# Rescheduling of the router's rank and slot matmuls, the first expert rows and the overflow bookkeeping in a block kernel with retention and hierarchical MoE

A Trainium2 kernel in raw Bass, reviewed for correctness before it was run.

## The reference

~~~python
import math
import jax, jax.numpy as jnp
from jax import lax
import numpy as np
D_MODEL = 1024
BATCH = 1
SEQ = 128
DEPTH = 1
DEC_BATCH = 1
DEC_SEQ = 512
PAST_LEN = 128
GRID_W = 64
CONV_W = 512
CONV_K = 3
RET_HEADS = 4
RET_DK = 128
RET_DV = 128
RET_W = RET_HEADS * RET_DV
MIX_W = CONV_W + RET_W
IN_COLS = 3 * CONV_W + 2 * RET_HEADS * RET_DK + 2 * RET_W
CHUNK = 128
N_GROUPS = 4
EXPERTS_PER_GROUP = 8
N_EXPERTS = N_GROUPS * EXPERTS_PER_GROUP
TOP_K_INNER = 2
D_EXPERT = 256
ROPE_BASE = 10000.0
EPS = 1e-6
kernel_name = "hybrid_conv_retention_hmoe_diffusion_step"
def rmsnorm(x, g):
    xf = x.astype(jnp.float32)
    r = xf * lax.rsqrt(jnp.mean(xf * xf, axis=-1, keepdims=True) + EPS)
    return (r * g.astype(jnp.float32)).astype(x.dtype)
def modulation(cvec, w, b, dtype):
    h = jax.nn.silu(cvec.astype(jnp.float32)) @ w.astype(jnp.float32) + b.astype(jnp.float32)
    h = h.reshape(cvec.shape[0], 1, 6 * D_MODEL).astype(dtype)
    return jnp.split(h, 6, axis=-1)
def conv3(u, w):
    pad = [(0, 0)] * (u.ndim - 2) + [(1, 1), (0, 0)]
    up = jnp.pad(u, pad)
    return w[0] * up[..., :-2, :] + w[1] * up[..., 1:-1, :] + w[2] * up[..., 2:, :]
def grid_rope(L):
    pos = jnp.arange(L)
    row = (pos // GRID_W).astype(jnp.float32)
    col = (pos % GRID_W).astype(jnp.float32)
    n_pairs = RET_DK // 4
    freqs = ROPE_BASE ** (-(jnp.arange(n_pairs, dtype=jnp.float32) * 2.0 / (RET_DK // 2)))
    ang = jnp.concatenate([row[:, None] * freqs, col[:, None] * freqs], axis=-1)
    return jnp.cos(ang), jnp.sin(ang)
def apply_rope(x, cos, sin):
    xe = x[..., 0::2]
    xo = x[..., 1::2]
    return jnp.stack([xe * cos - xo * sin, xe * sin + xo * cos], axis=-1).reshape(x.shape)
def retention_chunked(q, k, v, log_gamma, s0):
    Bsz, H, L, dk = q.shape
    dv = v.shape[-1]
    n = L // CHUNK
    def to_chunks(t):
        return jnp.moveaxis(t.reshape(Bsz, H, n, CHUNK, t.shape[-1]), 2, 0)
    qs, ks, vs = to_chunks(q), to_chunks(k), to_chunks(v)
    idx = jnp.arange(CHUNK, dtype=jnp.float32)
    diff = idx[:, None] - idx[None, :]
    causal = diff >= 0
    lg = log_gamma[:, None, None]
    decay_mask = jnp.where(causal, jnp.exp(jnp.where(causal, diff, 0.0) * lg), 0.0)
    q_decay = jnp.exp((idx + 1.0)[None, :] * log_gamma[:, None])[..., None]
    k_decay = jnp.exp((CHUNK - 1.0 - idx)[None, :] * log_gamma[:, None])[..., None]
    chunk_decay = jnp.exp(CHUNK * log_gamma)[:, None, None]
    def step(S, inp):
        qc, kc, vc = inp
        scores = jnp.einsum('bhid,bhjd->bhij', qc, kc) * decay_mask
        inner = jnp.einsum('bhij,bhje->bhie', scores, vc)
        cross = jnp.einsum('bhid,bhde->bhie', qc * q_decay, S)
        S_new = S * chunk_decay + jnp.einsum('bhjd,bhje->bhde', kc * k_decay, vc)
        return S_new, inner + cross
    S_final, out = lax.scan(step, s0, (qs, ks, vs))
    out = jnp.moveaxis(out, 0, 2).reshape(Bsz, H, L, dv)
    return out, S_final
def mixer(xn, w_in, conv_w, w_out, a_fwd, a_bwd, s_f0, s_b0, is_grid):
    Bsz, L, _ = xn.shape
    proj = xn @ w_in
    qk_w = RET_HEADS * RET_DK
    cuts = [CONV_W, 2 * CONV_W, 3 * CONV_W, 3 * CONV_W + qk_w, 3 * CONV_W + 2 * qk_w, 3 * CONV_W + 2 * qk_w + RET_W]
    gb, gc, h, q, k, v, g = jnp.split(proj, cuts, axis=-1)
    u = gc * h
    if is_grid:
        rows = L // GRID_W
        conv = conv3(u.reshape(Bsz, rows, GRID_W, CONV_W), conv_w).reshape(Bsz, L, CONV_W)
    else:
        conv = conv3(u, conv_w)
    y_conv = gb * conv
    def heads(t, d):
        return t.reshape(Bsz, L, RET_HEADS, d).transpose(0, 2, 1, 3).astype(jnp.float32)
    qh = heads(q, RET_DK)
    kh = heads(k, RET_DK) * (RET_DK ** -0.5)
    vh = heads(v, RET_DV)
    if is_grid:
        cos, sin = grid_rope(L)
        qh = apply_rope(qh, cos, sin)
        kh = apply_rope(kh, cos, sin)
    lg_f = jnp.log1p(-jnp.exp(a_fwd.astype(jnp.float32)))
    lg_b = jnp.log1p(-jnp.exp(a_bwd.astype(jnp.float32)))
    o_f, s_f = retention_chunked(qh, kh, vh, lg_f, s_f0.astype(jnp.float32))
    flip = lambda t: jnp.flip(t, axis=2)
    o_b, s_b = retention_chunked(flip(qh), flip(kh), flip(vh), lg_b, s_b0.astype(jnp.float32))
    o = o_f + flip(o_b)
    o = o * lax.rsqrt(jnp.mean(o * o, axis=-1, keepdims=True) + EPS)
    o = o.transpose(0, 2, 1, 3).reshape(Bsz, L, RET_W).astype(xn.dtype)
    y_ret = jax.nn.silu(g) * o
    out = jnp.concatenate([y_conv, y_ret], axis=-1) @ w_out
    return out, s_f, s_b
def hier_moe(xn, w_rg, b_rg, w_re, b_re, w1, w3, w2):
    Bsz, L, D = xn.shape
    t = xn.reshape(-1, D)
    T = t.shape[0]
    lg_group = (t @ w_rg).astype(jnp.float32) + b_rg.astype(jnp.float32)
    p_group = jax.nn.softmax(lg_group, axis=-1)
    gidx = jnp.argmax(lg_group, axis=-1)
    p_sel = jnp.take_along_axis(p_group, gidx[:, None], axis=-1)[:, 0]
    lg_exp = ((t @ w_re).astype(jnp.float32) + b_re.astype(jnp.float32)).reshape(T, N_GROUPS, EXPERTS_PER_GROUP)
    lg_in = jnp.take_along_axis(lg_exp, gidx[:, None, None], axis=1)[:, 0]
    topv, topi = lax.top_k(lg_in, TOP_K_INNER)
    w_sel = jax.nn.softmax(topv, axis=-1) * p_sel[:, None]
    eidx = gidx[:, None] * EXPERTS_PER_GROUP + topi
    gates = jnp.sum(jax.nn.one_hot(eidx, N_EXPERTS, dtype=jnp.float32) * w_sel[..., None], axis=1)
    gates = gates.astype(t.dtype)
    def expert_step(acc, inp):
        w1e, w3e, w2e, ge = inp
        hid = jax.nn.silu(t @ w1e) * (t @ w3e)
        return acc + ge[:, None] * (hid @ w2e), None
    acc, _ = lax.scan(expert_step, jnp.zeros_like(t), (w1, w3, w2, gates.T))
    return acc.reshape(Bsz, L, D)
def block(x, mod, s_f0, s_b0, is_grid, p):
    (norm_mix_g, norm_ffn_g, w_in, conv_w, a_fwd, a_bwd, w_out,
     w_rg, b_rg, w_re, b_re, w1, w3, w2) = p
    sh1, sc1, g1, sh2, sc2, g2 = mod
    xn = rmsnorm(x, norm_mix_g) * (1 + sc1) + sh1
    m, s_f, s_b = mixer(xn, w_in, conv_w, w_out, a_fwd, a_bwd, s_f0, s_b0, is_grid)
    x = x + g1 * m
    xn = rmsnorm(x, norm_ffn_g) * (1 + sc2) + sh2
    x = x + g2 * hier_moe(xn, w_rg, b_rg, w_re, b_re, w1, w3, w2)
    return x, s_f, s_b
def setup_inputs(seed: int = 0) -> dict:
    key = jax.random.key(seed)
    ks = jax.random.split(key, 24)
    f32 = jnp.float32
    nrm = lambda k, shape, s: jax.random.normal(k, shape, f32) * s
    base_decay = jnp.linspace(math.log(1.0 / 32.0), math.log(1.0 / 512.0), RET_HEADS, dtype=f32)
    st_shape = (DEC_BATCH, DEPTH, RET_HEADS, RET_DK, RET_DV)
    return {
        "x_prompt": nrm(ks[0], (BATCH, SEQ, D_MODEL), 1.0),
        "x_sample": nrm(ks[1], (DEC_BATCH, DEC_SEQ, D_MODEL), 1.0),
        "state_ret_fwd": nrm(ks[2], st_shape, 0.5),
        "state_ret_bwd": nrm(ks[3], st_shape, 0.5),
        "c": nrm(ks[4], (DEC_BATCH, D_MODEL), 1.0),
        "c_ctx": nrm(ks[5], (D_MODEL,), 1.0),
        "norm_mix_g": 1.0 + nrm(ks[6], (DEPTH, D_MODEL), 0.02),
        "norm_ffn_g": 1.0 + nrm(ks[7], (DEPTH, D_MODEL), 0.02),
        "w_ada": nrm(ks[8], (DEPTH, D_MODEL, 6 * D_MODEL), 0.5 * D_MODEL ** -0.5),
        "b_ada": nrm(ks[9], (DEPTH, 6 * D_MODEL), 0.02),
        "w_in": nrm(ks[10], (DEPTH, D_MODEL, IN_COLS), D_MODEL ** -0.5),
        "conv_w": nrm(ks[11], (DEPTH, CONV_K, CONV_W), CONV_K ** -0.5),
        "ret_decay_fwd": base_decay[None, :] + nrm(ks[12], (DEPTH, RET_HEADS), 0.01),
        "ret_decay_bwd": base_decay[None, :] + nrm(ks[13], (DEPTH, RET_HEADS), 0.01),
        "w_out": nrm(ks[14], (DEPTH, MIX_W, D_MODEL), MIX_W ** -0.5),
        "w_router_group": nrm(ks[15], (DEPTH, D_MODEL, N_GROUPS), D_MODEL ** -0.5),
        "b_router_group": nrm(ks[16], (DEPTH, N_GROUPS), 0.01),
        "w_router_expert": nrm(ks[17], (DEPTH, D_MODEL, N_EXPERTS), D_MODEL ** -0.5),
        "b_router_expert": nrm(ks[18], (DEPTH, N_EXPERTS), 0.01),
        "w_gate_e": nrm(ks[19], (DEPTH, N_EXPERTS, D_MODEL, D_EXPERT), D_MODEL ** -0.5),
        "w_up_e": nrm(ks[20], (DEPTH, N_EXPERTS, D_MODEL, D_EXPERT), D_MODEL ** -0.5),
        "w_down_e": nrm(ks[21], (DEPTH, N_EXPERTS, D_EXPERT, D_MODEL), D_EXPERT ** -0.5),
        "final_norm_g": 1.0 + nrm(ks[22], (D_MODEL,), 0.02),
    }
def reference(x_prompt, x_sample, state_ret_fwd, state_ret_bwd, c, c_ctx,
              norm_mix_g, norm_ffn_g, w_ada, b_ada, w_in, conv_w,
              ret_decay_fwd, ret_decay_bwd, w_out,
              w_router_group, b_router_group, w_router_expert, b_router_expert,
              w_gate_e, w_up_e, w_down_e, final_norm_g):
    xp = x_prompt
    xs = x_sample
    new_f = []
    new_b = []
    for l in range(DEPTH):
        p = (norm_mix_g[l], norm_ffn_g[l], w_in[l], conv_w[l], ret_decay_fwd[l], ret_decay_bwd[l], w_out[l],
             w_router_group[l], b_router_group[l], w_router_expert[l], b_router_expert[l],
             w_gate_e[l], w_up_e[l], w_down_e[l])
        mod_ctx = modulation(c_ctx[None, :], w_ada[l], b_ada[l], xp.dtype)
        mod_lat = modulation(c, w_ada[l], b_ada[l], xs.dtype)
        zeros = jnp.zeros((xp.shape[0], RET_HEADS, RET_DK, RET_DV), jnp.float32)
        xp, s_f, s_b = block(xp, mod_ctx, zeros, zeros, False, p)
        xs, _, _ = block(xs, mod_lat, state_ret_fwd[:, l], state_ret_bwd[:, l], True, p)
        new_f.append(s_f)
        new_b.append(s_b)
    y_prompt = rmsnorm(xp, final_norm_g)
    y_sample = rmsnorm(xs, final_norm_g)
    new_state_ret_fwd = jnp.stack(new_f, axis=1).astype(x_prompt.dtype)
    new_state_ret_bwd = jnp.stack(new_b, axis=1).astype(x_prompt.dtype)
    return (y_prompt, y_sample, new_state_ret_fwd, new_state_ret_bwd)
_drawn_inputs = setup_inputs
def setup_inputs(seed=0):
    import zlib
    import numpy as np
    out = dict(_drawn_inputs(seed))
    spreads = {}
    factors = {'state_ret_fwd': 3.157,
     'state_ret_bwd': 3.066,
     'norm_ffn_g': 4.75,
     'b_router_group': 8.0,
     'b_router_expert': 8.0,
     'final_norm_g': 2.825}
    for name, (base, spread) in spreads.items():
        noise = np.random.default_rng([zlib.crc32(name.encode()), seed]).standard_normal(out[name].shape)
        drawn = base * np.exp(spread * noise) if base else spread * noise
        out[name] = __import__('jax').numpy.asarray(drawn.astype(out[name].dtype))
    for name, factor in factors.items():
        out[name] = (out[name] * factor).astype(out[name].dtype)
    return out
~~~

## The kernel before

This version passed the check below.

Parts that the change does not touch are left out, as marked.

~~~python
from contextlib import ExitStack
import numpy as np
import concourse.bass as bass
from concourse import mybir
P = 128
D = 1024
KT = D // P
NT = 5
TOK = NT * P
LAT = TOK - P
GRID_W = 64
CB = 4
HEADS = 4
DH = 128
W = HEADS * DH
SL = 512
EXPERTS = 32
GROUPS = 4
PER_GROUP = 8
DE = 256
BLK = 64
OVB = 22
MAX_SPLIT = TOK // BLK - 1
PAIRS = EXPERTS // 2
EPS = 1e-6
RING = 4
NSLOT = 6
SLOT = KT * 2 * DE + 2 * D
ADA_FIRST = 4
ADA_ALL = 12
N_IN = 7
IN_ORDER = (1, 2, 0, 3, 4, 5, 6)
FIRST_EXPERT_ITEM = ADA_ALL + N_IN + 2
ADA_ORDER = (0, 2, 1, 3)
X_PARTS = (slice(0, 1), slice(1, 3), slice(3, 5))
MOD_TURNS = ((4, 5), (6,), (7,), (8,), (9,))
LATE_MODS = (10, 11)
ROW_MODS = (4, 5, 6, 7, 8, 9)
SUM_ROWS = 98
BIASED_ROWS = SUM_ROWS + len(ROW_MODS)
FAR = 65536
QUARTER = SL // 4
PIECE = KT * QUARTER
PIECES = 4 * N_IN
CONV_PIECES = 12
UNITS = 6
HALF_K = KT // 2
HALF_TOK = TOK // 2
SLOTS = (3, None, 1, 2) + (0, 1, 2, 0, 1, 2, 0) + (1, 2, 0, 3, 1, 2, 0, 3) + (1, 2)
E_SLOTS = (1, 2, 0, 4, 3, 5)
CHOICE = (640, 1280)
RANK = 256
BEFORE = 1920
BOTH = 1440
RANKED = 808
# ... lines 56 to 58 left out
ALU = mybir.AluOpType
ACT = mybir.ActivationFunctionType
X = mybir.AxisListType.X
CONSTS = {}
# ... lines 63 to 112 left out
def layer(nc, a, y_prompt, y_sample, new_f, new_b):
    kept_w = a["c_kept"].shape[1]
    early_w = a["c_early"].shape[1]
    xn2_rows = nc.dram_tensor("expert_in_rows", (TOK, D), F32, kind="Internal").ap()
    mod_rows = nc.dram_tensor("mod_rows", (4, 2, D), F32, kind="Internal").ap()
    half_rows = nc.dram_tensor("expert_out_rows", (2 * 2 * TOK, SL), F32, kind="Internal").ap()
    y_rows = half_rows.rearrange("(r h) n -> r (h n)", h=2)
    x1_rows = nc.dram_tensor("residual_rows", (TOK, D), F32, kind="Internal").ap()
    with ExitStack() as ctx:
        def sb(name, shape, dt=F32):
            return ctx.enter_context(nc.sbuf_tensor(name, shape, dt))
        def sem(name):
            return ctx.enter_context(nc.semaphore(name))
        bank = [ctx.enter_context(nc.psum_tensor(f"bank{b}", [P, SL], F32)) for b in range(8)]
# ... lines 127 to 350 left out
        def released(eng, slot, item):
# ... lines 352 to 361 left out
            else:
                eng.wait_ge(wout_mm, 2 * NT - 1 + s)
        block = ctx.enter_context(nc.Block())
        @block.sync
        def _(sp):
# ... lines 367 to 385 left out
            for n in (0, 1, ADA_FIRST, 2, 3):
                if n == ADA_FIRST:
                    lo = SL * IN_ORDER[0]
                    sp.dma_start(wide(n)[:, 0:HALF_K, :], win_v[:, 0:HALF_K, lo:lo + SL]).then_inc(first_in, 16)
                else:
                    lo = SL * ADA_ORDER[n]
                    sp.dma_start(wide(n), ada_v[:, :, lo:lo + SL]).then_inc(ada_second_in if n == 1 else ring_in[slot_of(n)], 16)
            lo = SL * IN_ORDER[0]
            sp.dma_start(wide(ADA_FIRST)[:, HALF_K:KT, :], win_v[:, HALF_K:KT, lo:lo + SL]).then_inc(ring_in[slot_of(ADA_FIRST)], 16)
            sp.dma_start(early, a["c_early"]).then_inc(decay_in, 16)
            for n, (kind, s) in enumerate(items):
# ... lines 397 to 401 left out
                elif kind == "in":
                    src = win_v[:, :, SL * IN_ORDER[s]:SL * IN_ORDER[s] + SL]
                else:
                    src = wout_v[:, :, SL * s:SL * s + SL]
                sp.dma_start(wide(n), src).then_inc(ring_in[slot_of(n)], 16)
            sp.wait_ge(new_out, 32)
            for c in range(3):
                sp.wait_ge(mod_out[c], 16)
                sp.wait_ge(rows_in[c], 32 if c == 3 else 16)
            gv = a["w_gate_e"][0].rearrange("e (p k) n -> e p k n", k=KT)
            uv = a["w_up_e"][0].rearrange("e (p k) n -> e p k n", k=KT)
# ... lines 413 to 447 left out
            normed_rows_away((2, 3))
            gate_of(3)
            released(sp, e_slot[1], FIRST_EXPERT_ITEM)
            gate_up_of(1)
            residual_rows_out(NT - 1)
            released(sp, e_slot[2], FIRST_EXPERT_ITEM)
            gate_up_of(2)
            residual_rows_away((NT - 1,))
            down_of(5)
            normed_rows_away((NT - 1,))
            sp.wait_ge(wout_mm, 2 * NT)
            sp.wait_ge(xe_mm, 2)
            down_of(3)
            released(sp, e_slot[4], FIRST_EXPERT_ITEM)
            sp.wait_ge(xe_in[0], 16)
            sp.wait_ge(xe_in[1], 16)
            gate_up_of(4)
            for n in range(NSLOT, EXPERTS):
                sp.wait_ge(gu_mm, n - NSLOT + 1)
                gate_up_of(n)
                sp.wait_ge(down_mm, n - NSLOT + 1)
                down_of(n)
            sp.wait_ge(gu_mm, EXPERTS - 2)
            kept_rows = x1_rows.rearrange("(t p) n -> p t n", p=P)
            sp.dma_start(x[:, 0:4, :], kept_rows[:, 0:4, :]).then_inc(x1_back, 16)
            sp.wait_ge(down_mm, EXPERTS - 2)
            sp.dma_start(x[:, 4, :], kept_rows[:, 4, :]).then_inc(x1_back, 16)
            sp.dma_start(g_fin, a["final_norm_g"].partition_broadcast(P)).then_inc(gfin_in, 16)
            sp.wait_ge(routed, 1)
            count = sp.value_load(ov_tab[0:1, OVB:OVB + 1], min_val=0, max_val=OVB // 2 - 1)
            with sp.If(count > 0):
# ... lines 479 to 492 left out
            for t in range(NT):
                sp.wait_ge(out_ready, t + 1)
                dst = y_prompt[0] if t == 0 else y_sample[0, P * (t - 1):P * t, :]
                sp.dma_start(dst, outb[:, t % 2, :]).then_inc(stored[t % 2], 16)
            sp.wait_ge(stored[0], 16 * 3)
            sp.wait_ge(stored[1], 16 * 2)
        @block.gpsimd
        def _(pool):
# ... lines 501 to 504 left out
            for p_ in range(PIECES):
# ... lines 506 to 510 left out
                if p_ == 4:
                    pool.dma_start(tail[1][:, 0:1024], a["c_rope"]).then_inc(small_in, 16)
                    for tap in range(3):
                        pool.dma_start(conv_w[:, tap, :], a["conv_w"][0, tap].rearrange("(m p) -> p m", p=P),
                                       allow_slow_non_contiguous=True).then_inc(small_in, 16)
                if p_ == 5:
                    pool.dma_start(w_router[:, :, 0:GROUPS],
# ... lines 518 to 534 left out
            def rows_back(c):
                if c == 3:
                    for half in range(2):
                        pool.dma_start(second_gate[BLK * half:BLK * half + BLK, :, :],
                                       mod_rows[c][:, SL * half:SL * half + SL].partition_broadcast(BLK)).then_inc(rows_in[c], 16)
                else:
                    pool.dma_start(rows[c], mod_rows[c].partition_broadcast(P)).then_inc(rows_in[c], 16)
            for c in range(3):
                mod_rows_out(c)
# ... lines 544 to 558 left out
            def gather_rows(p_, column):
                pool.indirect_dma_start(xe[:, p_, :], None, xn2_rows, bass.IndirectOffsetOnAxis(ap=column, axis=0),
                                        bounds_check=TOK - 1, oob_is_err=False).then_inc(xe_in[p_], 16)
            pool.wait_ge(x1_ready, 2 * NT)
            pool.wait_ge(ssq2_done, NT)
# ... lines 564 to 575 left out
            gather_rows(1, idx[:, 1:2])
            pool.wait_ge(xe_mm, 2)
            gather_rows(0, idx[:, 2:3])
            pool.wait_ge(mod_out[3], 16)
            rows_back(3)
            for m in range(PAIRS + 1):
                if 1 <= m < PAIRS - 2:
                    pool.wait_ge(xe_mm, 2 * (m + 1))
                    gather_rows(m % 2, idx[:, m + 2:m + 3])
                if m == 0:
# ... lines 586 to 592 left out
            with pool.If(count > 0):
                pool.wait_ge(idx_ov_ready, 1)
                for m in range(OVB // 2 - 1):
                    with pool.If(count > m):
                        pool.wait_ge(xe_mm, 2 * PAIRS + 2 * m)
                        gather_rows(0, idx_ov[:, m:m + 1])
                        if m == 0:
# ... lines 600 to 604 left out
        def _(act):
# ... lines 606 to 644 left out
            for kt in range(KT):
# ... lines 646 to 648 left out
                if kt % HALF_K == 0:
                    act.wait_ge(col_ready, 2 + 2 * (kt // HALF_K))
                act.activation(xnT[:, kt, 0:P], xnT[:, kt, 0:P], ACT.Identity, scale=scale[:, kt, 0:1],
                               bias=shift[:, kt, 0:1]).then_inc(xn_act, 1)
# ... lines 653 to 782 left out
            act.activation(rt[:, 65:70], rt[:, 60:65], ACT.Exp).then_inc(exp_out, 1)
            act.wait_ge(xe_mm, 2)
            act.activation(xeT[:, 0, 4:8, :], bank[1][:, :].rearrange("p (k s) -> p k s", k=4), ACT.Copy).then_inc(xe_ready, 1)
            for n in range(EXPERTS):
# ... lines 787 to 810 left out
        def _(pe):
# ... lines 812 to 853 left out
            def conv_step(piece, kt, w):
# ... lines 855 to 858 left out
                return last
            def unit(h, steps):
                piece, half = unit_of(h)
                if steps[0] == 0:
# ... lines 863 to 868 left out
                if steps[-1] == HALF_K - 1:
                    last.then_inc(proj_mm if half else low_mm, 1)
            unit(0, range(HALF_K))
            pe.wait_ge(xT_dve, NT)
# ... lines 873 to 927 left out
            def query_key_T(t):
# ... lines 929 to 931 left out
                for h in range(HEADS):
                    pe.transpose(bank[0][:, P * h:P * h + P], q[:, t, DH * h:DH * h + DH], ident)
                for h in range(HEADS):
                    last = pe.transpose(bank[1][:, P * h:P * h + P], kk[:, t, DH * h:DH * h + DH], ident)
                last.then_inc(qkT_mm, 1)
            def scores(t):
# ... lines 938 to 943 left out
                for h in range(HEADS):
                    last = pe.matmul(bank[2][:, P * h:P * h + P], kT[:, P * h:P * h + P], qT[:, P * h:P * h + P],
                                     start=True, stop=True)
                last.then_inc(sc_mm, 1)
            def mod_row(s):
# ... lines 949 to 955 left out
                pe.matmul(bank[7][32 * c:32 * c + 2, :], k("sel_rows")[0:BIASED_ROWS, at:at + 2], modsum[0:BIASED_ROWS, :],
                          start=True, stop=True).then_inc(modrow_mm, 1)
            query_key_T(0)
            scores(0)
            for t in range(NT):
# ... lines 961 to 967 left out
                for h in range(HEADS):
                    cols = slice(DH * h, DH * h + DH)
                    last = pe.matmul(bank[3][:, cols], sm[:, cols], v[:, t, cols], start=True, stop=(t == 0))
                    if t >= 1:
                        pe.matmul(bank[3][:, cols], qTf[t % 2][:, cols], sfw[:, cols], start=False, stop=False)
                        last = pe.matmul(bank[3][:, cols], qTb[t % 2][:, cols], sbk[:, t - 1, cols], start=False, stop=True)
                last.then_inc(o_mm, 1)
                if 1 <= t <= 3:
                    state_update(t, 4 + t)
                s = MOD_TURNS[t][0]
                mod_slice(s, N_IN + s, bank[6])
                if t + 1 < NT:
                    scores(t + 1)
                mod_row(s)
                pe.wait_ge(yr_ready, t + 1)
                if t >= 1:
                    pe.wait_ge(yT_ev, t)
                for h in range(HEADS):
                    last = pe.transpose(bank[5][:, P * h:P * h + P], q[:, t, DH * h:DH * h + DH], ident)
                last.then_inc(yT_mm, 1)
                for s in MOD_TURNS[t][1:]:
                    mod_slice(s, N_IN + s, bank[6])
                    mod_row(s)
            pe.wait_ge(yT_ev, NT)
            pe.wait_ge(modrow_ev, LATE_MODS[0] - ADA_FIRST)
            def project(t, half):
                n = 2 * t + half
                if t == 0:
                    landed(pe, ADA_ALL + N_IN + half)
                if n >= 4:
                    pe.wait_ge(x1_ready, n - 3)
                w = wide(ADA_ALL + N_IN + half)
                for kt in range(KT):
                    lhs = yconvT[:, kt, P * t:P * t + P] if kt < CB else yretT[:, t, kt - CB, :]
                    last = pe.matmul(bank[n % 4][:, :], lhs, w[:, kt, :], start=(kt == 0), stop=(kt == KT - 1))
                last.then_inc(wout_mm, 1)
            def router_T(t):
                pe.wait_ge(xn2_ready, t + 1)
                for kt in range(KT):
                    if t >= 1 and kt % 4 == 0:
                        pe.wait_ge(xn2T_ev, 2 * t - 1 + kt // 4)
                    last = pe.transpose(bank[4 + kt // 4][:, P * (kt % 4):P * (kt % 4) + P], xn2[t][:, kt:D:KT], ident)
                    if kt % 4 == 3:
                        last.then_inc(xn2T_mm, 1)
            def router(t, steps=range(KT)):
                pe.wait_ge(xn2T_ev, 2 * t + 2)
                if t >= 1:
                    pe.wait_ge(lg_ready, t)
                for kt in steps:
                    last = pe.matmul(bank[6][:, 0:GROUPS + EXPERTS], xn2T[:, t % 2, kt, :], w_router[:, kt, :],
                                     start=(kt == 0), stop=(kt == KT - 1))
                if steps[-1] == KT - 1:
                    last.then_inc(rt_mm, 1)
            def ranks(t):
                pe.wait_ge(chosen, t + 1)
                if t >= 1:
                    pe.wait_ge(placed, t)
                both = rt[:, BOTH + EXPERTS * (t % 2):BOTH + EXPERTS * (t % 2) + EXPERTS]
                pe.matmul(bank[7][:, 0:32], k("before"), both, start=True, stop=True)
                pe.matmul(bank[7][:, 32:64], k("ones").broadcast_to([P, P]), both, start=True, stop=True).then_inc(rank_mm, 1)
            def slots(t):
                pe.wait_ge(placed, t + 1)
                cols = slice(64 + PAIRS * t, 64 + PAIRS * t + PAIRS)
                for j in range(2):
                    mine = tagged(t, j).rearrange("p (e two) -> p two e", two=2)
                    for half in range(2):
                        last = pe.matmul(bank[7][BLK * half:BLK * half + BLK, cols], hit(t, j), mine[:, half, :],
                                         start=(j == 0), stop=(j == 1))
                last.then_inc(slot_mm, 1)
            pe.wait_ge(small_in, 16 * 8)
            for t in range(NT):
                project(t, 0)
                if t == 1:
                    project(t, 1)
                if t >= 1:
                    router_T(t - 1)
                if t == NT - 1:
                    router(t - 1)
                if t != 1:
                    project(t, 1)
                if 1 <= t < NT - 1:
                    router(t - 1)
                if t >= 3:
                    slots(t - 3)
                if t >= 2:
                    ranks(t - 2)
            def late_mod(n):
                s = LATE_MODS[n]
                pe.wait_ge(x1_ready, 2 * NT - 3 + n)
                pe.wait_ge(mod_ev, LATE_MODS[0])
                landed(pe, N_IN + s)
                w = wide(N_IN + s)
                for kt in range(KT):
                    j = kt % 4
                    last = pe.matmul(bank[2 + n][32 * j:32 * j + 32, :], cs[:, kt, :], w[:, kt, :],
                                     start=(kt < 4), stop=(kt >= 4))
                last.then_inc(mod_mm, 1)
            def late_mod_row(n):
                pe.wait_ge(mod_ev, LATE_MODS[n] + 1)
                if n == 0:
                    pe.wait_ge(modrow_ev, len(ROW_MODS))
                    pe.wait_ge(b_late_in, 16 * 2)
                pe.matmul(bank[2 + n][96:98, :], k("sel_rows")[0:SUM_ROWS + 1, 0:2], late_sum[n][0:SUM_ROWS + 1, :],
                          start=True, stop=True).then_inc(modrow_mm, 1)
            def first_rows():
                pe.wait_ge(x1_ready, 2 * NT)
                pe.wait_ge(xe_in[0], 16)
                for kt in range(KT):
                    pe.matmul(bank[kt // 4][:, P * (kt % 4):P * (kt % 4) + P], xe[:, 0, kt:D:KT], ident,
                              start=(kt % 4 == 0), stop=False, is_transpose=True, skip_group_check=True)
            def picked_rows():
                pe.wait_ge(picked, 1)
                for kt in range(KT):
                    last = pe.matmul(bank[kt // 4][:, P * (kt % 4):P * (kt % 4) + P], xn2[NT - 1][:, kt:D:KT], pick,
                                     start=False, stop=(kt % 4 == 3), skip_group_check=True)
                    if kt % 4 == 3:
                        last.then_inc(xe_mm, 1)
            late_mod(0)
            late_mod(1)
            router_T(NT - 1)
            slots(NT - 3)
            ranks(NT - 2)
            router(NT - 1, range(HALF_K))
            slots(NT - 2)
            router(NT - 1, range(HALF_K, KT))
            late_mod_row(0)
            late_mod_row(1)
            ranks(NT - 1)
            first_rows()
            picked_rows()
            slots(NT - 1)
            def out_table():
                pe.wait_ge(tags_ready, 1)
                for t in range(NT):
                    cols = slice(2 * EXPERTS * min(t, 1), 2 * EXPERTS * min(t, 1) + 2 * EXPERTS)
                    for j in range(2):
                        for half in range(2):
                            last = pe.matmul(bank[6][BLK * half:BLK * half + BLK, cols], hit(t, j), tag_out[:, t, j, :],
                                             start=(t < 2 and j == 0), stop=(t in (0, NT - 1) and j == 1))
                last.then_inc(table_mm, 1)
            def rows_T(p_, tiles):
                for kt in tiles:
                    last = pe.transpose(bank[kt // 4][:, P * (kt % 4):P * (kt % 4) + P], xe[:, p_, kt:D:KT], ident)
                    if kt % 4 == 3:
                        last.then_inc(xe_mm, 1)
            def gate_up(s, p_, pair, hid_before=None):
                for kt in range(KT):
                    lhs = xeT[:, pair, kt, BLK * p_:BLK * p_ + BLK]
                    pe.matmul(bank[2 + p_][0:BLK, 0:DE], lhs, w_gate(s)[:, kt, :], start=(kt == 0), stop=(kt == KT - 1))
                    if hid_before is not None and kt == KT - 1:
                        pe.wait_ge(hid_done, hid_before)
                    last = pe.matmul(bank[2 + p_][BLK:2 * BLK, 0:DE], lhs, w_up(s)[:, kt, :],
                                     start=(kt == 0), stop=(kt == KT - 1))
                last.then_inc(gu_mm, 1)
            def hidden_T(p_):
                for c in range(2):
                    last = pe.transpose(bank[4 + p_][:, BLK * c:BLK * c + BLK], hid[0:BLK, p_, P * c:P * c + P],
                                        ident[0:BLK, 0:BLK])
                last.then_inc(ht_mm, 1)
            def down(s, p_, hid_next=None):
                for c in range(2):
                    for half in range(2):
                        if hid_next is not None and c == 1 and half == 1:
                            pe.wait_ge(hid_done, hid_next)
                        last = pe.matmul(bank[6 + p_][BLK * half:BLK * half + BLK, :], hidT[:, p_, c, :],
# ... lines 1133 to 1144 left out
            for n in range(EXPERTS):
                s, p_, pair = e_slot[n % NSLOT], n % 2, (n // 2) % 2
                if n == EXPERTS - 1:
                    pe.wait_ge(hid_done, n)
                    hidden_T(1 - p_)
                    finish(n - 1)
                pe.wait_ge(ring_in[s], 16 * early_uses[s] + 32 * (n // NSLOT + 1))
                pe.wait_ge(xe_ready, 2 * (n // 2) + 2)
                if n >= 2:
                    pe.wait_ge(hid_done, n - 1)
                gate_up(s, p_, pair)
                if n == 0:
                    out_table()
                if 1 <= n < EXPERTS - 1:
                    pe.wait_ge(hid_done, n)
                    hidden_T(1 - p_)
                if n // 2 + 1 < PAIRS:
                    pe.wait_ge(xe_in[1 - pair], 16 * ((n // 2 + 1) // 2 + 1))
                    rows_T(1 - pair, range(4 * p_, 4 * p_ + 4))
                if 1 <= n < EXPERTS - 1:
                    finish(n - 1)
            pe.wait_ge(hid_done, EXPERTS)
            hidden_T((EXPERTS - 1) % 2)
            finish(EXPERTS - 1)
            pe.wait_ge(routed, 1)
            count = pe.value_load(ov_tab[0:1, OVB:OVB + 1], min_val=0, max_val=OVB // 2 - 1)
            with pe.If(count > 0):
                pe.wait_ge(ht_ready, EXPERTS)
                pe.wait_ge(ov_tags_ready, 1)
                for n in range(2 * NT):
                    lo = 64 * (1 + min(n // 2, 1))
                    for half in range(2):
                        pe.matmul(bank[5][BLK * half:BLK * half + BLK, lo:lo + 2 * OVB], hit_ov[:, n, :], tag_ov[:, n, :],
                                  start=(n in (0, 2)), stop=(n in (1, 2 * NT - 1)))
# ... lines 1179 to 1185 left out
                with pe.Fori(0, count) as m:
                    pe.wait_ge(xe_in[0], m * 16 + 16 * (PAIRS // 2 + 1))
                    rows_T(0, range(KT))
                    pe.wait_ge(xe_ready, m * 2 + (2 * PAIRS + 2))
                    for j in range(2):
                        s = e_slot[j]
                        pe.wait_ge(ring_in[s], m * 32 + (16 * early_uses[s] + 32 * (EXPERTS // NSLOT + 2)))
                        pe.wait_ge(down_in[s], m * 16 + 16 * (EXPERTS // NSLOT + 2))
                        gate_up(s, j, 0, None if j == 0 else m * 2 + (EXPERTS + 1))
                    for j in range(2):
                        hidden_T(j)
                        pe.wait_ge(ht_ready, m * 2 + (EXPERTS + 1 + j))
                        pe.wait_ge(y_ev, m * 2 + (EXPERTS - 1 + j))
                        down(e_slot[j], j, m * 2 + (EXPERTS + 2) if j == 0 else None)
        @block.vector
        def _(dve):
            steps = [0]
            def then(ins):
                steps[0] += 1
                ins.then_inc(step, 1)
                dve.wait_ge(step, steps[0])
            def tt(out, in0, in1, op):
                return dve.tensor_tensor(out, in0, in1, op)
            dve.memset(cs[:, :, :], 0.0).then_inc(cs_zero, 1)
            dve.wait_ge(kept_in, 16)
            for n, tiles in enumerate(X_PARTS):
# ... lines 1212 to 1216 left out
                for t in range(tiles.start, tiles.stop):
                    dve.tensor_scalar(diag[:, t, :], ident, stat[:, 3, t:t + 1], None, ALU.mult).then_inc(diag_ready, 1)
            def half_T(t):
                dve.wait_ge(xT_mm, 2 * t + 1)
                dve.tensor_copy(xnT[:, 0:4, P * t:P * t + P],
                                bank[4 + 2 * (t % 2)][:, :].rearrange("p (k t) -> p k t", k=4)).then_inc(xT_dve, 1)
            def mod_sum(n):
                dve.wait_ge(mod_mm, n + 1)
                if n >= 1:
                    dve.wait_ge(modcol_mm, n)
                dve.tensor_copy(modsum[0:SUM_ROWS, :], bank[n if n < 2 else 6][0:SUM_ROWS, :]).then_inc(mod_ev, 1)
            def columns(half):
                src = bank[7 if half else 2]
# ... lines 1230 to 1232 left out
                both = lambda cols: cols[:, part].rearrange("p (k a) -> p k a", a=1).broadcast_to([P, HALF_K, 2])
                tt(scale[:, part, :], pair(16), both(b_scale), ALU.add).then_inc(scale_sum, 1)
                tt(shift[:, part, :], pair(0), both(b_shift), ALU.add).then_inc(col_ready, 1)
                dve.wait_ge(scale_sum, half + 1)
                tt(scale[:, part, :], scale[:, part, :], both(g_mix), ALU.mult).then_inc(col_ready, 1)
# ... lines 1238 to 1358 left out
            for t in range(NT):
# ... lines 1360 to 1375 left out
                if t + 1 < NT:
                    masked(t + 1)
            dve.wait_ge(rows_in[0], 16)
            dve.wait_ge(x_again, 32)
            def residual(t, half):
                n = 2 * t + half
                cols = slice(SL * half, SL * half + SL)
                dve.wait_ge(wout_mm, n + 1)
                if n:
                    dve.wait_ge(x1_ready, n)
# ... lines 1386 to 1412 left out
            def first_max(values, desc, best, out):
                n = [P, values.shape[1]]
                tmp = eq4 if n[1] == GROUPS else eq8
                then(dve.tensor_reduce(best, values, X, ALU.max))
                then(dve.scalar_tensor_tensor(out=tmp, in0=values, scalar=best, in1=desc, op0=ALU.is_equal, op1=ALU.mult))
# ... lines 1418 to 1443 left out
            def first_row_table():
                dve.wait_ge(slot_mm, NT - 1)
                token, none = rt[:, 2522:2523], rt[:, 2538:2539]
                then(dve.tensor_reduce(token, bank[7][:, 64:64 + PAIRS * (NT - 1):PAIRS], X, ALU.add))
                then(dve.tensor_scalar(none, token, 0.0, float(FAR), ALU.is_equal, ALU.mult))
                dve.scalar_tensor_tensor(out=idx[:, 0:1], in0=token, scalar=-1.0, in1=none, op0=ALU.add,
                                         op1=ALU.add).then_inc(first_idx_ready, 1)
            def place(t):
                dve.wait_ge(rank_mm, t + 1)
                then(tt(rank(t), bank[7][:, 0:32], before(t), ALU.add))
                if t == NT - 1:
                    pick_slots(t)
                then(tt(before(t + 1), bank[7][:, 32:64], before(t), ALU.add))
                for j in range(2):
                    then(tt(spread.rearrange("p g j -> p (g j)"), choice(j, t), rank(t), ALU.mult))
                    then(dve.tensor_reduce(ranked(t, j), spread.rearrange("p g j -> p (g j)"), X, ALU.add))
                    dve.tensor_scalar(hit(t, j), k("slot_index"), ranked(t, j), None, ALU.is_equal)
                    last = dve.tensor_scalar(tagged(t, j), choice(j, t), k("token_tag")[:, t:t + 1], None, ALU.mult)
                last.then_inc(placed, 1)
            for t in range(NT):
                residual(t, 0)
                if t == 2:
                    then(dve.memset(before(0), 0.0))
                if t >= 2:
                    choose(t - 2)
                if t == NT - 1:
                    choose(t - 1)
                residual(t, 1)
                if t == 0:
                    dve.wait_ge(rows_in[2], 16)
                    dve.wait_ge(gffn_in, 16)
                    for side in range(2):
                        last = dve.scalar_tensor_tensor(out=rows[2][:, side, :], in0=rows[2][:, side, :], scalar=1.0, in1=g_ffn,
                                                        op0=ALU.add, op1=ALU.mult)
                    last.then_inc(scale2_ready, 1)
                    dve.wait_ge(rows_in[1], 16)
                second_norm(t)
                if t >= 2:
                    place(t - 2)
            place(NT - 2)
            first_row_table()
            choose(NT - 1)
            tt(rt[:, 60:65], rt[:, 170:175], rt[:, 165:170], ALU.subtract).then_inc(exp_in, 1)
            place(NT - 1)
            def row_table():
                dve.wait_ge(slot_mm, NT)
                token, none = rt[:, 2523:2538], rt[:, 2539:2554]
                then(dve.tensor_reduce(token, bank[7][:, 64:64 + PAIRS * NT].rearrange("p (t q) -> p q t", t=NT)[:, 1:PAIRS, :], X,
                                       ALU.add))
                then(dve.tensor_scalar(none, token, 0.0, float(FAR), ALU.is_equal, ALU.mult))
                dve.scalar_tensor_tensor(out=idx[:, 1:PAIRS], in0=token, scalar=-1.0, in1=none, op0=ALU.add,
                                         op1=ALU.add).then_inc(idx_ready, 1)
            def rows_evacuate(pair, half):
                dve.tensor_copy(xeT[:, pair, 4 * half:4 * half + 4, :],
                                bank[half][:, :].rearrange("p (k s) -> p k s", k=4)).then_inc(xe_ready, 1)
            def hidden(p_):
# ... lines 1500 to 1540 left out
            w_sel = rt[:, 10:20].rearrange("p (t j) -> p t j", j=2)
            def weights():
                dve.wait_ge(exp_out, 1)
                gsum, e21, w = rt[:, 0:5], rt[:, 65:70], rt[:, 5:10]
# ... lines 1545 to 1558 left out
            def out_rows():
                dve.wait_ge(table_mm, 1)
                dest, none = rt[:, 240:240 + EXPERTS], rt[:, 420:420 + EXPERTS]
                e_ = EXPERTS
                dve.tensor_copy(g_ctx, bank[6][:, e_:2 * e_])
                dve.tensor_copy(g_lat, bank[6][:, 3 * e_:4 * e_])
                then(dve.tensor_copy(dest, bank[6][:, 0:e_]))
                then(tt(dest, dest, bank[6][:, 2 * e_:3 * e_], ALU.add))
# ... lines 1567 to 1569 left out
                dve.wait_ge(row_out_ready, 1)
            def gate_rows(p_, lat, ctx_):
                then(dve.tensor_scalar(gate_row[:, p_, :], second_gate[:, 1, :], lat, None, ALU.mult))
                then(dve.scalar_tensor_tensor(out=gate_row[:, p_, :], in0=second_gate[:, 0, :], scalar=ctx_, in1=gate_row[:, p_, :],
                                              op0=ALU.mult, op1=ALU.add))
            def results(n, p_):
                dve.wait_ge(down_mm, n + 1)
                if n >= 2:
                    dve.wait_ge(y_out[p_], 16 * (n // 2))
                tt(ysb[:, p_, :], bank[6 + p_][:, :], gate_row[:, p_, :], ALU.mult).then_inc(y_ev, 1)
            def block_table():
                tab = rt[:, 2464:2465 + OVB]
                own = rt[:, 500:500 + OVB * EXPERTS].rearrange("p (b e) -> p b e", b=OVB)
                then(tt(own, row_over(ends, OVB), over(k("ov_index"), EXPERTS), ALU.is_le))
                then(dve.tensor_reduce(tab[:, 0:OVB], own, X, ALU.add))
                then(dve.tensor_scalar(tab[:, 0:OVB], tab[:, 0:OVB], float(EXPERTS - 1), None, ALU.min))
                pair_on = rt[:, 2490:2490 + OVB // 2]
                then(tt(pair_on, k("ov_index").rearrange("p (m two) -> p m two", two=2)[:, :, 0],
                        ends[:, EXPERTS - 1:EXPERTS].broadcast_to([P, OVB // 2]), ALU.is_lt))
                then(dve.tensor_reduce(tab[:, OVB:OVB + 1], pair_on, X, ALU.add))
                dve.tensor_copy(ov_tab[:, :], tab).then_inc(routed, 1)
            dve.wait_ge(xe_mm, 1)
            rows_evacuate(0, 0)
            row_table()
            weights()
            out_tags()
            for n in range(EXPERTS):
                if n == EXPERTS - 1:
                    results(n - 1, (n - 1) % 2)
                dve.wait_ge(silu_done, n + 1)
                hidden(n % 2)
                if n // 2 + 1 < PAIRS:
                    dve.wait_ge(xe_mm, n + 3)
                    rows_evacuate((n // 2 + 1) % 2, n % 2)
                if n == 0:
                    out_rows()
                    dve.wait_ge(rows_in[3], 32)
                if 1 <= n < EXPERTS - 1:
                    results(n - 1, (n - 1) % 2)
                gate_rows(n % 2, g_lat[:, n:n + 1], g_ctx[:, n:n + 1])
                if n == 0:
                    overflow_counts()
                elif n == 2:
                    overflow_slots()
                elif n == 4:
                    block_table()
            results(EXPERTS - 1, (EXPERTS - 1) % 2)
            count = dve.value_load(ov_tab[0:1, OVB:OVB + 1], min_val=0, max_val=OVB // 2 - 1)
            with dve.If(count > 0):
                def ov(ins, n):
                    ins.then_inc(ov_step, 1)
                    dve.wait_ge(ov_step, n)
                second = tagged_ov.rearrange("p (t j) b -> p t j b", j=2)[:, :, 1, :]
                on = tag_ov[:, :, OVB:2 * OVB]
                ov(dve.tensor_scalar(on, tagged_ov, 0.0, None, ALU.is_gt), 1)
                dve.tensor_copy(tag_ov[:, :, 0:OVB], tagged_ov)
                ov(dve.tensor_copy(rt[:, 240:250], rt[:, 10:20]), 2)
                ov(dve.scalar_tensor_tensor(out=tag_ov.rearrange("p (t j) b -> p t j b", j=2)[:, :, 1, 0:OVB],
                                            in0=on.rearrange("p (t j) b -> p t j b", j=2)[:, :, 1, :], scalar=float(TOK), in1=second,
                                            op0=ALU.mult, op1=ALU.add), 3)
# ... lines 1630 to 1645 left out
                for m in range(OVB // 2 - 1):
                    with dve.If(count > m):
                        for half in range(2):
                            dve.wait_ge(xe_mm, 2 * m + (2 * PAIRS + 1 + half))
                            rows_evacuate(0, half)
                        for j in range(2):
                            dve.wait_ge(silu_done, m * 2 + (EXPERTS + 1 + j))
# ... lines 1653 to 1686 left out
_OUTS = [((1, P, D), "float32"), ((1, LAT, D), "float32"), ((1, 1, HEADS, DH, DH), "float32"),
         ((1, 1, HEADS, DH, DH), "float32")]
_INS = ["x_prompt", "x_sample", "state_ret_fwd", "state_ret_bwd", "c", "c_ctx", "norm_mix_g", "norm_ffn_g", "w_ada",
        "b_ada", "w_in", "conv_w", "ret_decay_fwd", "ret_decay_bwd", "w_out", "w_router_group", "b_router_group",
        "w_router_expert", "b_router_expert", "w_gate_e", "w_up_e", "w_down_e", "final_norm_g"]
def kernel(**inputs):
# ... lines 1693 to 1702 left out
    a = {n[3:]: nc.dram_tensor(n, v.shape, mybir.dt.from_np(v.dtype), kind="ExternalInput").ap() for n, v in arrays.items()}
    outs = [nc.dram_tensor(f"out_{i}", s, mybir.dt.from_np(np.dtype(d)), kind="ExternalOutput").ap()
# ... lines 1705 to 1709 left out
~~~

## The change

The change shortens the stretch between the output projection and the first expert, and keeps TensorE busy through it. `ranks(2)` moves inside the last projection so that VectorE can run `place(2)` before the last residual, and the slot matmuls of the last tile run before `picked_rows`, so the row table and the second gather start earlier. Dummy matmuls in a free bank hold TensorE's clock up while it would otherwise wait. In the expert loop, pair 1 is transposed in one go at the second expert, the gate rows are built just before they are used, and the overflow tables move to experts 18 to 22.

~~~diff
--- before.py
+++ after.py
@@ -459,9 +459,8 @@
             sp.wait_ge(xe_mm, 2)
             down_of(3)
             released(sp, e_slot[4], FIRST_EXPERT_ITEM)
             sp.wait_ge(xe_in[0], 16)
-            sp.wait_ge(xe_in[1], 16)
             gate_up_of(4)
             for n in range(NSLOT, EXPERTS):
                 sp.wait_ge(gu_mm, n - NSLOT + 1)
                 gate_up_of(n)
@@ -989,19 +988,20 @@
                     mod_slice(s, N_IN + s, bank[6])
                     mod_row(s)
             pe.wait_ge(yT_ev, NT)
             pe.wait_ge(modrow_ev, LATE_MODS[0] - ADA_FIRST)
-            def project(t, half):
+            def project(t, half, steps=range(KT)):
                 n = 2 * t + half
                 if t == 0:
                     landed(pe, ADA_ALL + N_IN + half)
-                if n >= 4:
+                if n >= 4 and steps[0] == 0:
                     pe.wait_ge(x1_ready, n - 3)
                 w = wide(ADA_ALL + N_IN + half)
-                for kt in range(KT):
+                for kt in steps:
                     lhs = yconvT[:, kt, P * t:P * t + P] if kt < CB else yretT[:, t, kt - CB, :]
                     last = pe.matmul(bank[n % 4][:, :], lhs, w[:, kt, :], start=(kt == 0), stop=(kt == KT - 1))
-                last.then_inc(wout_mm, 1)
+                if steps[-1] == KT - 1:
+                    last.then_inc(wout_mm, 1)
             def router_T(t):
                 pe.wait_ge(xn2_ready, t + 1)
                 for kt in range(KT):
                     if t >= 1 and kt % 4 == 0:
@@ -1042,15 +1042,19 @@
                 if t >= 1:
                     router_T(t - 1)
                 if t == NT - 1:
                     router(t - 1)
-                if t != 1:
+                if t == NT - 1:
+                    project(t, 1, range(HALF_K + 1))
+                    ranks(t - 2)
+                    project(t, 1, range(HALF_K + 1, KT))
+                elif t != 1:
                     project(t, 1)
                 if 1 <= t < NT - 1:
                     router(t - 1)
                 if t >= 3:
                     slots(t - 3)
-                if t >= 2:
+                if 2 <= t < NT - 1:
                     ranks(t - 2)
             def late_mod(n):
                 s = LATE_MODS[n]
                 pe.wait_ge(x1_ready, 2 * NT - 3 + n)
@@ -1081,22 +1085,27 @@
                     last = pe.matmul(bank[kt // 4][:, P * (kt % 4):P * (kt % 4) + P], xn2[NT - 1][:, kt:D:KT], pick,
                                      start=False, stop=(kt % 4 == 3), skip_group_check=True)
                     if kt % 4 == 3:
                         last.then_inc(xe_mm, 1)
+            def clock(turns):
+                for _ in range(turns):
+                    pe.matmul(bank[5][:, 0:P], ident, ident, start=True, stop=True)
             late_mod(0)
+            slots(NT - 3)
+            ranks(NT - 2)
             late_mod(1)
             router_T(NT - 1)
-            slots(NT - 3)
-            ranks(NT - 2)
             router(NT - 1, range(HALF_K))
             slots(NT - 2)
             router(NT - 1, range(HALF_K, KT))
             late_mod_row(0)
             late_mod_row(1)
+            clock(14)
             ranks(NT - 1)
+            clock(8)
             first_rows()
+            slots(NT - 1)
             picked_rows()
-            slots(NT - 1)
             def out_table():
                 pe.wait_ge(tags_ready, 1)
                 for t in range(NT):
                     cols = slice(2 * EXPERTS * min(t, 1), 2 * EXPERTS * min(t, 1) + 2 * EXPERTS)
@@ -1157,11 +1166,11 @@
                     out_table()
                 if 1 <= n < EXPERTS - 1:
                     pe.wait_ge(hid_done, n)
                     hidden_T(1 - p_)
-                if n // 2 + 1 < PAIRS:
+                if n // 2 + 1 < PAIRS and n >= 1:
                     pe.wait_ge(xe_in[1 - pair], 16 * ((n // 2 + 1) // 2 + 1))
-                    rows_T(1 - pair, range(4 * p_, 4 * p_ + 4))
+                    rows_T(1 - pair, range(4 * p_, 4 * p_ + 4) if n > 1 else range(KT))
                 if 1 <= n < EXPERTS - 1:
                     finish(n - 1)
             pe.wait_ge(hid_done, EXPERTS)
             hidden_T((EXPERTS - 1) % 2)
@@ -1467,8 +1476,9 @@
                 if t >= 2:
                     choose(t - 2)
                 if t == NT - 1:
                     choose(t - 1)
+                    place(t - 2)
                 residual(t, 1)
                 if t == 0:
                     dve.wait_ge(rows_in[2], 16)
                     dve.wait_ge(gffn_in, 16)
@@ -1477,9 +1487,9 @@
                                                         op0=ALU.add, op1=ALU.mult)
                     last.then_inc(scale2_ready, 1)
                     dve.wait_ge(rows_in[1], 16)
                 second_norm(t)
-                if t >= 2:
+                if 2 <= t < NT - 1:
                     place(t - 2)
             place(NT - 2)
             first_row_table()
             choose(NT - 1)
@@ -1587,32 +1597,36 @@
                 then(tt(pair_on, k("ov_index").rearrange("p (m two) -> p m two", two=2)[:, :, 0],
                         ends[:, EXPERTS - 1:EXPERTS].broadcast_to([P, OVB // 2]), ALU.is_lt))
                 then(dve.tensor_reduce(tab[:, OVB:OVB + 1], pair_on, X, ALU.add))
                 dve.tensor_copy(ov_tab[:, :], tab).then_inc(routed, 1)
+            weights()
+            row_table()
             dve.wait_ge(xe_mm, 1)
             rows_evacuate(0, 0)
-            row_table()
-            weights()
             out_tags()
             for n in range(EXPERTS):
                 if n == EXPERTS - 1:
                     results(n - 1, (n - 1) % 2)
                 dve.wait_ge(silu_done, n + 1)
                 hidden(n % 2)
-                if n // 2 + 1 < PAIRS:
-                    dve.wait_ge(xe_mm, n + 3)
-                    rows_evacuate((n // 2 + 1) % 2, n % 2)
+                if n // 2 + 1 < PAIRS and n >= 1:
+                    for half in ((0, 1) if n == 1 else (n % 2,)):
+                        dve.wait_ge(xe_mm, 2 * (n // 2) + 3 + half)
+                        rows_evacuate((n // 2 + 1) % 2, half)
                 if n == 0:
                     out_rows()
-                    dve.wait_ge(rows_in[3], 32)
                 if 1 <= n < EXPERTS - 1:
+                    if n == 1:
+                        dve.wait_ge(rows_in[3], 32)
+                    gate_rows(1 - n % 2, g_lat[:, n - 1:n], g_ctx[:, n - 1:n])
                     results(n - 1, (n - 1) % 2)
-                gate_rows(n % 2, g_lat[:, n:n + 1], g_ctx[:, n:n + 1])
-                if n == 0:
+                if n >= EXPERTS - 2:
+                    gate_rows(n % 2, g_lat[:, n:n + 1], g_ctx[:, n:n + 1])
+                if n == 18:
                     overflow_counts()
-                elif n == 2:
+                elif n == 20:
                     overflow_slots()
-                elif n == 4:
+                elif n == 22:
                     block_table()
             results(EXPERTS - 1, (EXPERTS - 1) % 2)
             count = dve.value_load(ov_tab[0:1, OVB:OVB + 1], min_val=0, max_val=OVB // 2 - 1)
             with dve.If(count > 0):
~~~

## The check

The check is the build for the chip, then a run in the instruction-level simulator with its race detector on. The run must end, and the outputs must be finite and agree with the reference within bounds. The ways it can end:

A. it passes
B. a data race: two accesses to the same memory (SBUF, PSUM or DRAM) that nothing orders, a PSUM bank conflict among them
C. a semaphore race: a wait that different increments can meet, or an increment or clear that is not ordered with a wait and can change what the wait sees
D. deadlock or hang: instructions wait on each other for ever, whether the build finds the cycle, the simulator stops, or the run times out
E. NaN or inf turns up in an output or on the way
F. wrong values: finite, but they differ from the reference by more than the check allows
G. a read of memory that was never written or still holds another tile's data, or an access out of bounds
H. the build refuses the kernel: no space, an operand or instruction that the hardware rules do not allow, or a check of the builder such as low-precision accumulation
I. the chip stops the program with an error

## The review, before the run

**Bank 7, the place of least trust.** PE writes it in `ranks(t)` (columns 0:64) and `slots(t)` (columns 64+16t onward). DVE reads it in `place(t)` (0:32, then 32:64) and in the row tables.

In the old order, the next bank 7 write after `ranks(t)` was always `slots(t)`. That one waits `placed >= t + 1`, so PE never wrote the bank while `place(t)` could read it.

The new order at t = 4 on PE is:
- `project(4, 1, range(HALF_K + 1))`
- `ranks(2)`, which waits `chosen >= 3` and `placed >= 2`, then raises `rank_mm` to 3
- the last three projection matmuls, in bank 1
- `slots(1)`, which waits only `placed >= 2`, already met by `place(1)`

DVE runs `choose(2)`, `choose(3)`, then `place(2)`. That waits `rank_mm >= 3` and reads `bank[7][:, 0:32]` and `bank[7][:, 32:64]`. `slots(1)` writes `bank[7]` columns 80:96 on all partitions, and `placed` reaches 3 only after those reads.

Nothing orders `slots(1)` against `place(2)`. Their columns are disjoint, but bank and quadrants are the same. The Trainium skill's page "PSUM — Partial Sum Buffer" says a TensorE write and a VectorE access to one bank and quadrant at once collide even at different addresses. Three matmuls on PE against one `choose` on DVE is timing, not an order. Running `slots(1)` before `ranks(2)` would restore the invariant.

**Rest of the bank 7 chain: safe.**
- `slots(2)` waits `placed >= 3`, so `place(2)` is done; `ranks(3)` follows it.
- `slots(3)` waits 4. `ranks(4)` needs `chosen >= 5`, which DVE raises after `first_row_table` has read.
- `slots(4)` waits 5, and `row_table` waits `slot_mm >= 5`.

**Split projection.** The n = 9 group stays open in bank 1 while bank 7 is written. Start clears written-bits only in its own bank. `wout_mm` still rises once per half.

**Deadlock at t = 4.** `place(2)` needs `ranks(2)`, which needs `choose(2)`. That lies behind `residual(4,0)`, which needs only `project(4,0)`. There is no cycle.

**`clock`.** It writes bank 5. `router(4)` has already waited `xn2T_ev >= 10`, so bank 5 is evacuated. Later users are PE itself or wait on later PE increments.

**`first_rows`, `slots(4)`, `picked_rows`.** Banks 0 and 1 keep their open groups, and the slots go to bank 7. `place(4)` has no visible wait on `xe_mm`, so no cycle appears.

**Earlier gather into `xe[:, 1, :]`.** It may now overlap `picked_rows`, which reads `xn2[NT - 1]` and `pick`. `xe` is live beside every weight slot, so it should not share their memory. The allocation lines are not shown, so a little doubt remains.

**Removed `xe_in[1]` wait on SP.** Slot reuse is still guarded by `released(...)` and `xe_mm >= 2`. The wait looks like DMA pacing.

**Pair 1 rows.** PE at n = 1 raises `xe_mm` to 3 and 4; DVE waits 3 and 4 there. At n = 2 and 3 both sides meet at 5 and 6. `gate_up` at n = 2 waits `xe_ready >= 4`, which guards the reuse of bank 0.

**Gate rows.** Experts 0 to 29 are built at iterations 1 to 30, expert 30 at n = 30 and expert 31 at n = 31, each before its `results`. The `rows_in[3]` wait precedes the first read of `second_gate`.

**Overflow work at 18, 20, 22.** The relative order is kept, and `routed` is awaited only after the expert loops. The reload of `x` waits `gu_mm >= 30`, which needs `hid_done >= 28`, later than DVE iteration 22.

**Numerics.** The values are unchanged in kind.

Chances: A 0.24, B 0.66, C 0.02, D 0.03, E 0.01, F 0.02, G 0.01, H 0.01, I 0.00.

Forecast: B

## The result

The version failed with a data race.

~~~text
PsumBankConflict: PSUM bank conflict (core 0): DVE READ(bank7) and the earlier PE WRITE(bank7) both use PSUM bank 7, partitions 0-31, and nothing orders them: the earlier instruction is PE instruction #1519 and engine DVE is only synchronized with PE instructions through #1513. Two engines may not access one 2048-byte PSUM bank within the same 32-partition quadrant at the same time, reads included and whether or not their bytes overlap (here partitions 0-63 on PE and 0-127 on DVE): the bank is one single-ported RAM per partition and the hardware does not arbitrate. On trn2 the NEFF runs to completion and NRT reports TRAINIUM_NC_ERROR_TYPE_PSUM_COLLISION (NRT_EXEC_COMPLETED_WITH_ERR, code 1004), a colliding read can return corrupted data and a colliding Activation or DVE write is mostly dropped; measured for every pairing of a PE write, an Activation read or write and a DVE read or write in one block, clean across quadrants and across banks. Order the two with a semaphore wait, or put them on different banks. (neuron-cc's scheduler fences such pairs, in a pass concourse does not run; Tile serializes the accesses to each PSUM bank.)
Prior Instruction I-3166 :  PE Matmult out=[dt.float32@bank7_set+80:[[512, 64], [1, 16]]] in=[dt.float32@b_ada_rows_set+224:[[512, 128], [2, 16]], dt.float32@modsum_set+192:[[512, 128], [1, 64]]] start_tensor_calc=False stop_tensor_calc=True tile_size=(128, 64) tile_position=(0, 0) 
Current Instruction I-5192 : DVE TensorTensor wait:S[rank_mm]>=3 out=[dt.float32@arena_cd_set+2880:[[5120, 128], [1, 32]]] in=[dt.float32@bank7_set:[[512, 128], [1, 32]], dt.float32@arena_cd_set+4544:[[5120, 128], [1, 32]]] op=AluOpType.add  update:S[dve_step]++1
~~~

## The repair

A later version passed the same check. Against the failing version:

~~~diff
--- before.py
+++ after.py
@@ -1045,19 +1045,19 @@
                     router(t - 1)
                 if t == NT - 1:
                     project(t, 1, range(HALF_K + 1))
                     ranks(t - 2)
                     project(t, 1, range(HALF_K + 1, KT))
                 elif t != 1:
                     project(t, 1)
                 if 1 <= t < NT - 1:
                     router(t - 1)
-                if t >= 3:
+                if t == 3:
                     slots(t - 3)
                 if 2 <= t < NT - 1:
                     ranks(t - 2)
             def late_mod(n):
                 s = LATE_MODS[n]
                 pe.wait_ge(x1_ready, 2 * NT - 3 + n)
                 pe.wait_ge(mod_ev, LATE_MODS[0])
                 landed(pe, N_IN + s)
                 w = wide(N_IN + s)
@@ -1084,18 +1084,20 @@
                 for kt in range(KT):
                     last = pe.matmul(bank[kt // 4][:, P * (kt % 4):P * (kt % 4) + P], xn2[NT - 1][:, kt:D:KT], pick,
                                      start=False, stop=(kt % 4 == 3), skip_group_check=True)
                     if kt % 4 == 3:
                         last.then_inc(xe_mm, 1)
             def clock(turns):
                 for _ in range(turns):
                     pe.matmul(bank[5][:, 0:P], ident, ident, start=True, stop=True)
             late_mod(0)
+            pe.wait_ge(placed, NT - 2)
+            slots(NT - 4)
             slots(NT - 3)
             ranks(NT - 2)
             late_mod(1)
             router_T(NT - 1)
             router(NT - 1, range(HALF_K))
             slots(NT - 2)
             router(NT - 1, range(HALF_K, KT))
             late_mod_row(0)
             late_mod_row(1)
~~~

## Which parts matter

Each of these was run through the same check:

- only the part of the repair at lines 1054 to 1054 (from `if t >= 3:`) of the failing version: deadlocked ("DeadlockException: Deadlock detected! / simulate(): machine quiescent with 29 timeline(s) still parked — deadlock: /   core 0 I-1244: parked on SemWait { wait: SyncWait { sync_type: semaphore, id: 201, ant_name: Some("exp_in"), wait_mode: sem_ge_imm, wait_value: Some(1), wait_reg: None }, receive_overhead_ns: 8 }")
- only the part of the repair at lines 1093 to 1093 (from `slots(NT - 3)`) of the failing version: failed with a data race, as before

## Why

**The fault.** The change moved `ranks(t - 2)` ahead of `slots(t - 3)` in the last trip of the projection loop, but `slots` kept its old wait. With `t = 4`, PE issues these in order:

- the five matmuls of `project(t, 1, range(HALF_K + 1))`
- `ranks(2)`, which writes `bank[7]` columns 0:64 and raises `rank_mm` to 3
- the three matmuls of `range(HALF_K + 1, KT)`, which go to bank 1
- `slots(1)`, which writes `bank[7]` columns 80:96

In the same trip DVE runs `choose(2)`, `choose(3)` and then the moved `place(t - 2)`, that is `place(2)`. It waits for `rank_mm` to reach 3 and reads `bank[7][:, 0:32]`, then `bank[7][:, 32:64]`.

`slots(1)` opens with `pe.wait_ge(placed, t + 1)`, a wait for 2. `ranks(2)` has already waited for the same value. `place(2)` raises `placed` to 3 only after its reads. So no semaphore orders `slots(1)` against `place(2)`, in either direction.

**The message.** The prior PE write is at `bank7_set+80`, and 80 = 64 + 16 · 1, so it belongs to `slots(1)`. It covers 64 partitions from 0 with `start_tensor_calc=False`, which is `j == 1`, `half == 0`. The DVE instruction waits for `rank_mm` at 3 and reads columns 0:32. It is the first `tt` of `place(2)`.

The instruction numbers fit. If #1513 is the matmul of `ranks(2)` that raises `rank_mm`, then #1514 to #1516 are the three projection matmuls. #1517 and #1518 are the `j == 0` halves of `slots(1)`, and #1519 is its third matmul. The column ranges differ, but both accesses use bank 7 in the two quadrants of partitions 0 to 63.

In the old order `slots(1)` came before `ranks(2)`. The `rank_mm` increment therefore covered it, and the next bank 7 write, `slots(2)`, waited for `placed` at 3.

**The repair.** `if t == 3:` stops the loop from issuing `slots(1)`, so only `slots(0)` stays there. After the loop, `pe.wait_ge(placed, NT - 2)` waits for 3 and `slots(NT - 4)` issues `slots(1)`. That wait is met only when `place(2)` is through, so its reads of bank 7 precede the write. This is a true order and not a silenced check. The explicit wait carries the order, because `slots(1)` alone still asks only for 2. The repair without that wait was not run.

**The parts.** Line 1054 alone removed the racing instruction, and the run reached a deadlock instead of the race. `slots(1)` was then never issued. On DVE, `first_row_table` comes after `place(3)` and before `choose(4)`, and it waits for `slot_mm` at `NT - 1`, which is 4. Up to `ranks(4)` PE runs only `slots(0)`, `slots(2)` and `slots(3)`, so the count stops at 3.

On PE, `ranks(4)` stands after `slots(3)` and before `slots(4)`, and waits for `chosen` at 5, which comes from `choose(4)`. DVE thus waits for an increment that PE cannot reach, and PE waits for DVE. `exp_in`, the wait the message names, is raised on DVE just after `choose(NT - 1)`, so its waiter is held too.

The part at line 1093 alone left the loop's `slots(1)` in place, and the race came back. Both parts of this repair are needed, since together they move one call.

**Unrelated.** `clock`, the dropped `xe_in[1]` wait, the joint transposes of pair 1, the moved gate rows and the later overflow steps are unchanged in the version that passed.

**Another repair.** Issuing `slots(1)` before `ranks(2)` within the last trip would restore the old order without a new wait. It was not run.

## On a chip

Yes, if the two accesses overlap in time. The Trainium skill's page "PSUM — Partial Sum Buffer" reports that a PE write against a VectorE access in one bank and quadrant raises a collision error with status 1004, and that colliding reads mostly return wrong data, here the ranks that decide the slots. Only the simulator was run, so whether three matmuls and one `choose` would bring the two together on silicon is not shown.

## The review in hindsight

The review named the exact pair and the right letter. The deciding step was to list every bank 7 write by `ranks` and `slots` and ask, for each, which value of `placed` it waits for. That gave `slots(1)` "waits only `placed >= 2`, already met by `place(1)`", while `place(2)` was still to read. It also did not let the disjoint columns 80:96 and 0:32 settle the matter, and it treated the distance of three matmuls as timing and not as an order.

Its suggested cure, `slots(1)` before `ranks(2)`, agrees with the code, but the repair that passed took another way and this one was not run. Its leftover doubt about the earlier gather into `xe[:, 1, :]` did not come true: that part is unchanged in the version that passed.

## What to carry to other kernels

When a change swaps two producers that write one PSUM bank, redo the list of every write and read of that bank. For each write, check that its wait covers every read by another engine that can now be in flight, and for each read, that its wait covers the writes issued before it; a wait that was enough in the old order may already be met in the new one. Count by bank and quadrant, not by column, because disjoint columns of one bank and quadrant can still collide. When a call is moved out of a loop, check both halves of the move: dropping it starved a semaphore count here, and adding it again without dropping the old one left the race.
